# A change to a kernel

A Trainium2 kernel in raw Bass. Each change is traced through the code before it is run; then its result is given, and at the end why.

## The inputs

From the reference program:

~~~python
D_MODEL = 1024
BATCH = 1
SEQ = 512
DEPTH = 2
RG_WIDTH = D_MODEL // 2
RG_BLOCKS = 8
RG_BLOCK = RG_WIDTH // RG_BLOCKS
CONV_WIDTH = 4
RG_C = 8.0
GLA_HEADS = 4
GLA_VDIM = D_MODEL // 2
GLA_KDIM = GLA_VDIM // 2
GLA_HK = GLA_KDIM // GLA_HEADS
GLA_HV = GLA_VDIM // GLA_HEADS
GLA_LOWRANK = 16
GLA_GATE_TAU = 16.0
GLA_CHUNK = 64
EVEN_IN = 2 * RG_WIDTH + 2 * GLA_KDIM + 2 * GLA_VDIM + GLA_LOWRANK
MIX_WIDTH = RG_WIDTH + GLA_VDIM
FOX_HEADS = 16
FOX_HD = D_MODEL // FOX_HEADS
FOX_BLOCK = 128
ODD_IN = 4 * D_MODEL + FOX_HEADS
D_FF = 4 * D_MODEL
N_EVEN = (DEPTH + 1) // 2
N_ODD = DEPTH // 2
ALPHA = (2 * DEPTH) ** 0.25
BETA = (8 * DEPTH) ** -0.25
LN_EPS = 1e-5
RMS_EPS = 1e-6
HEAD_DIM = 64
ATTN_SCALE = HEAD_DIM ** -0.5
ROPE_THETA = 10000.0
Q_BLOCK = 128
NEG_INF = -1e30
NORM_EPS = 1e-6
A_HEADS = D_MODEL // (4 * HEAD_DIM)
A_KV_HEADS = max(1, A_HEADS // 2)
A_WINDOW = 128
B_HEADS = D_MODEL // (4 * HEAD_DIM)
B_KV_HEADS = 1
CMP_STRIDE = 16
SLC_LEN = 64
def setup_inputs(seed=0):
    out = dict(first_inputs(seed))
    for name, value in second_inputs(seed + 1).items():
        if name != "x":
            out[name + "_2"] = value
    return out
def setup_inputs(seed=0):
    import zlib
    import numpy as np
    out = dict(_drawn_inputs(seed))
    spreads = {}
    factors = {'ev_conv_b': 3.51,
     'ev_rg_ba': 54.325,
     'ev_rg_bx': 37.568,
     'ev_gla_w_up': 3.088,
     'ev_gla_b_up': 8.0,
     'ev_gla_norm_g': 6.621,
     'od_b_f': 37.488,
     'od_q_norm_g': 8.0,
     'od_k_norm_g': 8.0,
     'mlp_b1': 3.945,
     'mlp_b2': 2.772,
     'ada_b_2': 3.769,
     'attn_sinks_2': 8.0,
     'cmp_k_w1_2': 4.316,
     'cmp_k_w2_2': 4.387,
     'cmp_pe_k_2': 8.0,
     'cmp_pe_v_2': 8.0,
     'gdn_norm_2': 2.7}
    for name, (base, spread) in spreads.items():
        noise = np.random.default_rng([zlib.crc32(name.encode()), seed]).standard_normal(out[name].shape)
        drawn = base * np.exp(spread * noise) if base else spread * noise
        out[name] = jnp.asarray(drawn.astype(out[name].dtype))
    for name, factor in factors.items():
        out[name] = (out[name] * factor).astype(out[name].dtype)
    return out
~~~

## The kernel

This version passes the check below. Parts that the changes do not touch are left out, as marked.

~~~python
import collections
import numpy as np
import concourse.bass as bass
from concourse import mybir
from concourse.alu_op_type import AluOpType as ALU
P = 128
D = 1024
T = 512
KT = D // P
NTB = T // P
RING = 4
NSPLIT = 3
# ... lines 13 to 28 left out
N_CMP = T // 16 - 1
GH = 4
# ... lines 31 to 35 left out
        self.at, self.n = {}, 0
        for name, width in items:
            self.at[name] = (self.n, width)
            self.n += width
CONST = Columns([("ident", 128), ("ones", 128), ("mean", 128), ("mean4", 128), ("one64", 128), ("mean64", 128), ("tri", 128),
# ... lines 41 to 104 left out
    pk, pn = -k % D, -n % P
# ... lines 106 to 114 left out
        part = w[a:a + per].transpose(1, 0, 2).reshape(P, -1)
# ... lines 116 to 120 left out
        panels = panels_of(np.asarray(w))
        per = len(panels) // len(keys)
        assert per * len(keys) == len(panels), keys
        for n, key in enumerate(keys):
# ... lines 125 to 133 left out
        for half in range(2):
# ... lines 135 to 158 left out
    for half in range(2):
# ... lines 160 to 182 left out
    for key in panel_keys():
# ... lines 184 to 209 left out
def panel_keys():
    def with_ada(panels, a, b):
        out, n = [], len(panels)
        for i, key in enumerate(panels):
# ... lines 214 to 218 left out
        for half in range(2):
# ... lines 220 to 235 left out
    keys = []
    for n in range(4):
        keys += [("ada", 2 * n), ("ada", 2 * n + 8), ("ada", 2 * n + 1), ("ada", 2 * n + 9), ("xr", n)]
    keys += [("q", 0), ("rg",), ("zl",), ("q", 1), ("k", 0), ("k", 1)]
# ... lines 240 to 247 stand in the diff
    return keys
# ... lines 249 to 256 left out
    def step(self, name, by=1):
        sem = self.sem(name)
        self.value[name] += by
        return sem, by
    def mark(self, name, *event, by=1):
        sem = self.sem(name)
        self.value[name] += by
        self.also(name, *event)
        return sem, by
    def also(self, name, *event):
        assert event not in self.made, event
        self.made[event] = (name, self.value[name])
    def last(self, name):
        return self.sem(name), self.value[name]
    def at(self, *event):
        if not self.table:
            return self.sem("unknown"), 1
        name, value = self.table[event]
        return self.sem(name), value
def build(nc, io, table):
    ev = Ledger(nc, table)
    at, mark, step, last = ev.at, ev.mark, ev.step, ev.last
    v, s, g, pe, sp = nc.vector, nc.scalar, nc.gpsimd, nc.tensor, nc.sync
    B = [nc.alloc_psum_tensor(f"bank{k}", [P, 512], F32) for k in range(8)]
    KEYS = panel_keys()
    PANELS = {}
    for n, key in enumerate(KEYS):
# ... lines 284 to 289 left out
    U = sb("work", [P, KT, T])
    UHI = sb_alias("in_high", nc.sbuf_base, [P, KT, T], F32R)
    ULO = sb("in_low", [P, KT, T], F32R)
    U2 = sb_alias("work_2", nc.sbuf_base, [P, KT, T], F32)
    M = sb("mixer_out", [P, KT, T])
    H = sb("hidden", [P, 32, T])
    HSPLIT = sb_alias("hidden_split", nc.sbuf_base, [P, 2, HALF, T], F32R)
    ring = sb("weight_ring", [P, RING, KT * P])
    WHI = sb("weights_high", [P, NSPLIT, KT * P], F32R)
    W2HI = sb_alias("work_3", nc.sbuf_base, [P, NSPLIT, KT * P], F32)
    WLO = sb("weights_low", [P, NSPLIT, KT * P], F32R)
# ... lines 301 to 307 left out
    COL = sb("columns", [P, 256])
# ... lines 309 to 311 left out
    def const(name, rows=P):
        c, w = CONST.at[name]
        return C[0:rows, c:c + w]
# ... lines 315 to 321 left out
    ident, ones = const("ident"), const("ones")
# ... lines 323 to 328 left out
    blk = lambda b: slice(b * P, b * P + P)
    chunk = lambda c: slice(c * 64, c * 64 + 64)
    r4 = lambda ap: ap.rearrange("p (b c) -> p b c", b=NTB)
    over = lambda ap: ap.rearrange("p (a c) -> p a c", a=1).broadcast_to([P, 2 * NTB, 64])
    r8 = lambda ap: ap.rearrange("p (n c) -> p n c", n=2 * NTB)
    half = lambda z: slice(64 * z, 64 * z + 64)
# ... lines 335 to 337 left out
    u_split = lambda k: (UHI[:, k, :], ULO[:, k, :])
# ... lines 339 to 344 left out
    split_turn = {n: i for i, n in enumerate(split_panels)}
    ada_panels = {key[1]: n for n, key in enumerate(KEYS) if key[0] == "ada"}
    hyb_turn = lambda l: split_turn[PANELS[("hyb_out", l, 0)][0]]
    def ahead(key):
        turn = split_turn[PANELS[key][-1]]
        i = turn + NSPLIT - 1
        for l in range(L2):
            if turn < hyb_turn(l):
                i = min(i, hyb_turn(l))
        return split_panels[min(i, len(split_panels) - 1)] + 1
# ... lines 355 to 357 left out
    OG = [Q, Q + 1, K_, K_ + 1]
# ... lines 359 to 368 left out
    NF = H[0:FOX_H, 31, :]
# ... lines 370 to 375 stand in the diff
    tok = wide(AV, 3).rearrange("p (b c) -> p b c", b=NTB)
    av, vsw, sm = (tok[:, :, n * P:n * P + P] for n in range(3))
# ... lines 378 to 383 stand in the diff
    kcmp, vcmp = H[:, CMP, 0:N_CMP], H[0:N_CMP, CMP, 64:128]
# ... lines 385 to 387 left out
    UT, KDEC = 4, 8
    PMB, ATL, XM, XTM, PM, KBG, VBT, EG = range(8)
# ... lines 390 to 394 left out
    gw = lambda e, n: ulo(n) if e == 0 else U[:, n, :]
    ga = lambda h: (B[0], B[6])[h % 2]
    gb_ = lambda h: (B[1], B[7])[h % 2]
# ... lines 398 to 400 left out
    qk = lambda l, h: split_tile(l, 1, h)
    wt = lambda l, h: split_tile(l, 2, h)
    pk = lambda e, n: U2[:, n, 256 * e:256 * e + 256]
    pkb = lambda e, n, z, b: U2[half(z), n, 256 * e + 64 * b:256 * e + 64 * b + 64]
    level_pair = lambda k: M[:, 4 + k % 2, :]
    level_block = lambda e, k, z, b: M[half(z), 4 + k % 2, 256 * e + 64 * b:256 * e + 64 * b + 64]
    out64 = lambda bank, z, b: bank[half(z), 64 * b:64 * b + 64]
    lev = const("levels")
    heads = lambda n: ulo(n).rearrange("p (h e) -> p h e", h=GH)
    state = (heads(4), heads(6))
    v_new = (heads(5), heads(7))
    decay = glast.rearrange("p (h c) -> p h c", h=GH)
    def fox_items():
        items = []
        for hp in range(KT):
# ... lines 416 to 425 left out
        items = []
        add, mul, c0 = const("cmp_add"), const("cmp_mul"), CONST.at["band"][0]
        for hp in range(2):
# ... lines 429 to 438 left out
        for hp in range(2):
# ... lines 440 to 469 left out
    STEPS = {(1 + n // 2, n % 2): what for n, what in enumerate(delta_steps())}
# ... lines 471 to 476 left out
    B_of = lambda key: bank_of[key]
    def rope_raw(key):
        return H[:, BQ + key[2], :] if key[0] == "bq" else TMP[:, 0, 0:T]
    def hidden_ready(event, n, k, a=0):
        return (*event, a + n - 2) if k == 0 else (*event, a + n - 1) if k == n - 1 else None
    def tensor_program():
# ... lines 483 to 486 left out
        def gemm_bank(key):
            turns.append(key)
            bank_of[key] = B[len(turns) % 2]
            if len(turns) > 2:
                pe.wait_ge(*at("evicted", turns[-3]))
            return bank_of[key]
# ... lines 493 to 505 left out
        def gemm(key, x, ktiles=KT, ready=None):
            bank = gemm_bank(key)
            k = 0
            for n in PANELS[key]:
                z = split_turn[n] % NSPLIT
                pe.wait_ge(*at("low", n))
                for j in range(min(KT, ktiles - k)):
                    if ready is not None and ready(k) is not None:
                        pe.wait_ge(*at(*ready(k)))
                    cols = slice(j * P, j * P + P)
                    high, low = x(k)
                    pe.matmul(bank[:, :], WHI[:, z, cols], high, start=(k == 0), stop=False)
                    pe.matmul(bank[:, :], WHI[:, z, cols], low, start=False, stop=False)
                    ins = pe.matmul(bank[:, :], WLO[:, z, cols], high, start=False, stop=(k == ktiles - 1))
# ... lines 520 to 525 stand in the diff
                pe.wait_ge(*at("low", n))
            for k in range(KT + 2):
                between(k)
                for bank, n, j in zip(banks, used, (k, k - 2)):
# ... lines 530 to 533 left out
                    z, cols = split_turn[n] % NSPLIT, slice(j * P, j * P + P)
                    high, low = x(j)
                    pe.matmul(bank[:, :], WHI[:, z, cols], high, start=(j == 0), stop=False)
                    pe.matmul(bank[:, :], WHI[:, z, cols], low, start=False, stop=False)
                    ins = pe.matmul(bank[:, :], WLO[:, z, cols], high, start=False, stop=(j == KT - 1))
# ... lines 539 to 546 stand in the diff
                for j in range(i * per, min(KT, (i + 1) * per)):
                    cols = slice((j - i * per) * width, (j - i * per + 1) * width)
                    for b in range(NTB):
                        out = banks[b][:, 0:width]
                        pe.matmul(out, UHI[:, j, blk(b)], WHI[:, z, cols], start=(j == 0), stop=False)
                        pe.matmul(out, UHI[:, j, blk(b)], WLO[:, z, cols], start=False, stop=False)
                        ins = pe.matmul(out, ULO[:, j, blk(b)], WHI[:, z, cols], start=False, stop=(j == KT - 1))
                ins.then_inc(*mark("panels_used", "used", n))
            ev.also("panels_used", *event)
# ... lines 556 to 597 left out
        def project(key, i, ready, first=0):
# ... lines 599 to 706 left out
        def paired_attention(name, items, probs, turn_banks, slots, begin, fill, out_free):
            n = len(items) // 2
            for d in range(slots):
                if d < n:
                    begin(d)
# ... lines 712 to 730 stand in the diff
                    pair = [(items[i], PT[0:min(P, items[i]["width"]), i % 2, :]) for i in (2 * d - 4, 2 * d - 3)]
# ... lines 732 to 734 left out
                    for c in range(m):
                        for it, turned in pair:
# ... lines 737 to 742 stand in the diff
                    if 1 <= d <= n:
                        i = 2 * d - 2 + z
                        w, bank = items[i]["width"], turn_banks[i % len(turn_banks)]
# ... lines 746 to 752 left out
        def fox():
            gemm(("fl",), u_split, ready=lambda k: ("norm_out", "ln", 1, k))
            gemm_tok(("fv", 0), 4, 2, 512, ("fv", 0), B[4:8])
            def norm(hp, z):
                bank = gemm_bank(("fnorm", hp, z))
# ... lines 758 to 780 stand in the diff
                    if d == 0:
# ... lines 782 to 903 left out
        def attention_and_delta(l):
            def begin(d):
                if d == 0:
                    pe.wait_ge(*at("cmp_done", l))
# ... lines 908 to 913 stand in the diff
                    ins.then_inc(*mark("tensor_gdn", "gdn_norm", l, h))
# ... lines 915 to 918 left out
        def delta_step(l, name, *which):
            if name == "rows":
# ... lines 921 to 927 stand in the diff
                            ins = pe.matmul(out64(gb_(h), z, NTB * n + b), c4(x)[:, b, h:h + 1].broadcast_to([P, 64]),
                                            ident[:, half(z)], start=True, stop=True)
                ins.then_inc(*mark("tensor_gdn", "gdn_rows", l, h))
            elif name == "tok":
# ... lines 932 to 934 left out
# ... lines 935 to 941 stand in the diff
                e = h % 2
                pe.wait_ge(*at("gdn_kbg", l, h))
                pe.wait_ge(*at("gdn_kdec", l, h))
# ... lines 945 to 950 left out
# ... lines 951 to 961 stand in the diff
                hs, k = which
                pe.wait_ge(*at("gdn_mask", l, hs, k))
                for h in hs:
# ... lines 965 to 987 stand in the diff
                    pe.wait_ge(*at("gdn_pc", l, h, 5))
                for turn_ in range(2):
# ... lines 990 to 994 left out
            elif name == "uw":
                hs, turn_ = which
                if turn_ == 0:
                    for h in hs:
                        pe.wait_ge(*at("gdn_xtm_k", l, h, 5))
# ... lines 1000 to 1045 stand in the diff
        gemm_pair([("even_out", 0), ("even_out", 1)], u_split, lambda k: ("even_low", k),
# ... lines 1047 to 1061 left out
    def vector_program():
# ... lines 1063 to 1075 left out
        def prepare(upto):
            nonlocal prepared
            while prepared < upto:
                n = prepared
                prepared += 1
                if KEYS[n][0] == "ada":
                    modulation(n, KEYS[n][1])
                elif n in split_turn:
                    low(n)
# ... lines 1085 to 1186 left out
        def norm_split(event, gain, shift, root, ready=None):
# ... lines 1188 to 1362 left out
        def paired_attention(name, items, probs, turn_banks, slots, bias, fill, end):
            n, sem = len(items) // 2, "vector_attention"
            for d in range(slots):
# ... lines 1366 to 1399 left out
                if 1 <= d <= n:
                    i = 2 * d - 1
                    w, bank = items[i]["width"], turn_banks[i % len(turn_banks)]
                    rows, cols = min(P, w), P * -(-w // P)
# ... lines 1404 to 1407 left out
        def fox():
# ... lines 1409 to 1411 left out
            softplus_neg(sem, H[0:FOX_H, 30, :], z, tmp, "fl")
# ... lines 1413 to 1416 left out
            def normed(hp, z):
                dst = fox_tile(hp, z)
                v.wait_ge(*at("fox_rms", hp, z))
                v.scalar_tensor_tensor(dst, dst, QG if z == 0 else vec1("fox_kg"), H[:, 9, :], ALU.mult,
# ... lines 1421 to 1431 stand in the diff
                v.wait_ge(*at("bias_landed", 2 * hp + e))
                v.tensor_tensor(part, part, const("causal"), ALU.add).then_inc(*step("vector_attention"))
                v.wait_ge(*last("vector_attention"))
# ... lines 1435 to 1444 stand in the diff
            def end(d):
                if d % 4 == 3:
                    hp = d // 4
                    v.wait_ge(*at("fox", "product", d))
# ... lines 1449 to 1510 left out
            softplus_neg(sem, gc, gcol, gl, ("gcol", l))
# ... lines 1512 to 1514 left out
                    *(mark(sem, "gcol", l) if b == NTB - 1 else step(sem)))
# ... lines 1516 to 1564 left out
            def fill(d, part):
                if d == 0:
                    delta_columns(l, part)
                if (d, part) in STEPS:
                    delta_step(l, *STEPS[d, part])
                if (d, part) == (HYB_SLOTS - 2, 0):
                    gated_half(l, 1)
                if d == HYB_SLOTS - 1:
                    for h in (2 * part, 2 * part + 1):
                        v.wait_ge(*at("gdn_rms", l, h))
                        v.tensor_tensor(M[:, 4 + h, :], M[:, 4 + h, :], ulo(4 + h), ALU.mult).then_inc(
                            *mark("vector_gdn", "gdn_mix", l, h))
                    for h in (2 * part, 2 * part + 1):
                        input_low(4 + h, M[:, 4 + h, :], ("hyb_high", l, 4 + h), ("hyb_low", l, 4 + h))
# ... lines 1579 to 1585 left out
        def delta_columns(l, part):
            sem = "vector_gdn"
            if part == 0:
# ... lines 1589 to 1593 left out
                v.scalar_tensor_tensor(crow, lnq, -0.5, gc, ALU.mult, ALU.add).then_inc(*step(sem))
                v.wait_ge(*last(sem))
                v.scalar_tensor_tensor(ngc, lnk, -0.5, gc, ALU.mult, ALU.subtract).then_inc(*step(sem))
                v.wait_ge(*last(sem))
                v.tensor_tensor(gle, gl, ngc, ALU.add).then_inc(*mark(sem, "gdn_exponents", l))
            else:
# ... lines 1600 to 1605 stand in the diff
            def level(hs, k):
# ... lines 1607 to 1613 stand in the diff
            if name == "rows":
# ... lines 1615 to 1623 left out
            elif name == "tok":
                h, = which
                e = h % 2
# ... lines 1627 to 1633 stand in the diff
                v.wait_ge(*at("gdn_kk", l, h))
                v.tensor_tensor(pk(e, ATL), ga(h)[:, 0:256], pk(e, PMB), ALU.mult).then_inc(*step(sem))
                if e == 0:
                    inner(e, h)
                else:
# ... lines 1639 to 1647 stand in the diff
            elif name == "p":
# ... lines 1649 to 1663 left out
            elif name == "last":
                v.wait_ge(*at("gdn_last", l, which[0]))
                for e, h in enumerate(which[0]):
                    v.tensor_tensor(pk(e, XTM), pk(e, XTM), gb_(h)[:, 0:256], ALU.subtract).then_inc(
                        *mark(sem, "gdn_xtm_k", l, h, 5))
            elif name == "uw":
                if which == ((2, 3), 1):
                    v.wait_ge(*at("gdn_w", l, (2, 3)))
# ... lines 1672 to 1681 stand in the diff
                                    ALU.mult).then_inc(*step(sem))
# ... lines 1683 to 1686 left out
            elif name == "kv":
                c, = which
# ... lines 1689 to 1696 stand in the diff
        scales = V1[:, c0:c0 + 96].rearrange("p (s x) -> p s x", x=24)[:, :, 8:24]
        v.tensor_scalar(scales, scales, 1.0, None, ALU.add).then_inc(*step("modulations"))
        scales = V1[:, c0 + 96:c0 + 192].rearrange("p (s x) -> p s x", x=24)[:, :, 8:16]
        v.tensor_scalar(scales, scales, 1.0, None, ALU.add).then_inc(*step("modulations"))
# ... lines 1701 to 1727 left out
    def scalar_program():
# ... lines 1729 to 1735 left out
        def prepare(upto):
            nonlocal prepared
            while prepared < upto:
                n = prepared
                prepared += 1
                if n in split_turn:
                    high(n)
        def evict(key, dst, func=ACT.Copy, view=lambda z: z, **kw):
# ... lines 1744 to 1763 left out
        def inv_sqrt(sem, bank, eps, out, event, scale=1.0, key=None):
# ... lines 1765 to 1926 left out
            def root(h):
                s.wait_ge(*at("gla_norm", h))
                inv_sqrt(sem, B[2 + h], 1e-6, H[:, IT + h, :], ("gla_rms", h), scale=1.0 / P)
# ... lines 1930 to 1967 left out
        def fox():
# ... lines 1969 to 1973 left out
            softplus(sem, z, tmp, "fl")
            evict_blocks(("fv", 0), ("fv", 0, 3), B[4:8], lambda b: H[:, 12 + 2 * b, :], 512, ("fv_out", 0))
            def raw(hp, z):
                key, tile = ("fk" if z else "fq", hp), fox_tile(hp, z)
                evict(key, tile)
                s.wait_ge(*at("evicted", key))
                s.activation(H[:, 8 + 2 * z, :], tile, ACT.Square).then_inc(*mark(sem, "fox_square", hp, z))
            def root(hp, z):
                s.wait_ge(*at("fox_mean", hp, z))
                if z:
                    s.wait_ge(*at("fox_q", hp))
                elif hp:
                    s.wait_ge(*at("fox_k", hp - 1))
                inv_sqrt(sem, B_of(("fnorm", hp, z)), 1e-6, H[:, 9, :], ("fox_rms", hp, z), key=("fnorm", hp, z))
            def gate(hp):
                gt = fox_tile(hp, 2)
                if hp > 1:
                    s.wait_ge(*at("fox_mix", hp - 2))
                evict(("fg", hp), gt, ACT.Exp, scale=-1.0)
                s.wait_ge(*at("evicted", ("fg", hp)))
                s.activation(gt, gt, ACT.Ln, bias=1.0).then_inc(*step(sem))
# ... lines 1995 to 2016 stand in the diff
# ... lines 2017 to 2047 left out
                s.activation(H[64:P, high_, :], M[64:P, src, :], ACT.Copy).then_inc(*mark(sem, "swapped", l, event))
# ... lines 2049 to 2079 left out
            softplus(sem, gcol, gl, ("gcol", l))
# ... lines 2081 to 2152 left out
            def fill(d, part):
                if (d, part) == (0, 0):
                    s.wait_ge(*at("gdn_exponents", l))
                    s.activation(glast, B[7][:, 32:64], ACT.Exp).then_inc(*step("scalar_gdn"))
                    s.activation(brow, COL[:, 64:80], ACT.Exp, scale=0.5).then_inc(*step("scalar_gdn"))
                    s.activation(gle, gle, ACT.Exp).then_inc(*step("scalar_gdn"))
                    s.activation(bege, bege, ACT.Exp).then_inc(*mark("scalar_gdn", "gdn_exp", l))
                if (d, part) in STEPS:
                    delta_step(l, *STEPS[d, part])
                for h in NORM_HEADS.get((d, part), ()):
                    s.wait_ge(*at("gdn_norm", l, h))
                    inv_sqrt("scalar_gdn", norm_bank(h), 1e-6, ulo(4 + h), ("gdn_rms", l, h), scale=1.0 / P)
                for h in {(HYB_SLOTS - 1, 0): (0, 1), (HYB_SLOTS - 1, 1): (2, 3)}.get((d, part), ()):
                    input_high(4 + h, M[:, 4 + h, :], ("gdn_mix", l, h), ("hyb_high", l, 4 + h))
# ... lines 2167 to 2172 left out
        def delta_step(l, name, *which):
            sem = "scalar_gdn"
            if name == "rows":
# ... lines 2176 to 2178 left out
                s.activation(gw(e, EG), ga(h)[:, :], ACT.Exp).then_inc(*mark(sem, "gdn_eg", l, h))
                s.wait_ge(*at("gdn_decay", l, h))
                s.activation(pk(e, PM), pk(e, PM), ACT.Exp).then_inc(*mark(sem, "gdn_pm", l, h))
            elif name == "tok":
# ... lines 2183 to 2194 stand in the diff
                    s.activation(pk(e, XM), ga(h)[:, 0:256], ACT.Copy).then_inc(*mark(sem, "gdn_xm", l, h, 1))
            elif name == "p":
                hs, k = which
                s.wait_ge(*at("gdn_p", l, hs, k))
                for e, h in enumerate(hs):
                    s.activation(pk(e, PM), gb_(h)[:, 0:256], ACT.Copy).then_inc(*mark(sem, "gdn_pc", l, h, k))
            elif name == "uw":
                hs, turn_ = which
                s.wait_ge(*at("gdn_w" if turn_ else "gdn_w_half", l, hs))
                for h in hs:
                    if turn_:
                        s.activation(wt(l, h), gb_(h)[:, :], ACT.Copy).then_inc(*mark(sem, "gdn_uw", l, h))
                    else:
                        s.activation(H[:, UT + h, :], ga(h)[:, :], ACT.Copy).then_inc(*step(sem))
# ... lines 2209 to 2211 left out
                    input_high(c - 1, M[:, c - 1, :], ("hyb_mix", l, c - 1), ("hyb_high", l, c - 1))
# ... lines 2213 to 2220 stand in the diff
                    s.activation(U[:, 4:8, cols], M[:, 4:8, cols], ACT.Square).then_inc(*mark(sem, "gdn_square", l, c // 4))
# ... lines 2222 to 2274 left out
        for n, key in enumerate(KEYS):
# ... lines 2276 to 2324 left out
~~~

## The check

Each version is built for the chip and then run in the instruction-level simulator with its race detector on. The run must end, and the outputs must be finite and agree with the reference within bounds. A version can fail by a data race, a semaphore race, a deadlock, NaN or inf, wrong values, a read of memory that it has not written, or a refusal by the build. The simulator fills memory that was never written with NaN and refuses most reads of bytes that still belong to an earlier tile.

## Change 1, to the kernel above

~~~diff
--- before.py
+++ after.py
@@ -240,8 +240,9 @@
     keys += with_ada([("v", n) for n in range(4)] + [(n, m) for n in ("yr", "gg") for m in range(4)], 16, 24)
     keys += with_ada([("even_out", m) for m in range(KT)], 24, 40)
     keys += with_ada(mlp(0), 40, 96)
-    keys += [("fl",)] + [("fv", 0, n) for n in range(4)] + [("fq", 0)] + [("fv", 1, n) for n in range(4)]
-    keys += [("fk", 0), ("fg", 0)] + [(n, hp) for hp in range(1, KT) for n in ("fq", "fk", "fg")]
+    keys += [("fl",)] + [("fv", 0, n) for n in range(4)] + [("fq", 0), ("fk", 0)] + [("fv", 1, n) for n in range(4)]
+    for hp in range(KT):
+        keys += [("fq", hp + 1), ("fk", hp + 1), ("fg", hp)] if hp < KT - 1 else [("fg", hp)]
     keys += [("fox_out", m) for m in range(KT)]
     keys += with_ada(mlp(1), 96, 160)
     keys += mixer(0) + with_ada(ffn(0), 160, 192) + mixer(1) + ffn(1)
@@ -370,6 +371,7 @@
     QG = COL[:, 80:81]
     fox_tile = lambda hp, z: H[:, 4 * (hp % 2) + z, :]
     fox_bias = lambda hd: H[:, 20 + hd % 4, :]
+    FOX_FILL = ((("fq", 0, 0, 7),), (("fq", 0, 7, 8), ("fk", 0, 0, 4)), (("fk", 0, 4, 8),), (("fg", -1, 0, 8),))
     FOX_PROBS = [PB[:, 0, :], PB[:, 1, :], PB[:, 2, :], H[:, 24, :]]
     AK, KC, VC, KSW, XK = 4, 5, 6, 7, 30
     AQ, BQ, BQR, AV, VSW, SM, CMP, KS2, KW2, AK2 = 16, 18, 20, 22, 23, 24, 25, 26, 27, 28
@@ -378,6 +380,10 @@
     SMC = COL[:, 128:256]
     beta, gcol, gc, gl, bege, gle, lnq, lnk = (SMC[:, z * 16:z * 16 + 16] for z in range(8))
     ngc, brow, crow = gc, gl, lnq
+    beta_s, bege_s, gle_s = gcol, lnk, COL[:, 64:80]
+    scan_kv = lambda h: (B[1], B[0])[h % 2][:, 256 + P * (h // 2):256 + P * (h // 2) + P]
+    scan_o = lambda h: B[6 + h % 2][:, 64 * (h // 2):64 * (h // 2) + 64]
+    of_head = lambda h, ap, swapped: swapped if h % 2 else ap
     c4 = lambda ap: ap.rearrange("p (b h) -> p b h", b=NTB)
     xw = lambda ap: ap.rearrange("p (j n) -> p j n", j=16)
     hid = PT[:, 1, 0:4 * 32].rearrange("p (w m n) -> p w m n", w=2, m=2)
@@ -520,6 +526,22 @@
                     k += 1
                 ins.then_inc(*mark("panels_used", "used", n))
             ev.also("panels_used", "gemm", key)
+        def gemm_some(key, a, b):
+            bank = gemm_bank(key) if a == 0 else B_of(key)
+            n, = PANELS[key]
+            z = split_turn[n] % NSPLIT
+            if a == 0:
+                pe.wait_ge(*at("low", n))
+            for j in range(a, b):
+                cols = slice(j * P, j * P + P)
+                high, low = u_split(j)
+                pe.matmul(bank[:, :], WHI[:, z, cols], high, start=(j == 0), stop=False)
+                pe.matmul(bank[:, :], WHI[:, z, cols], low, start=False, stop=False)
+                ins = pe.matmul(bank[:, :], WLO[:, z, cols], high, start=False, stop=(j == KT - 1))
+            if b == KT:
+                ins.then_inc(*mark("panels_used", "used", n))
+                ev.also("panels_used", "gemm", key)
+            return ins
         def gemm_pair(keys, x, ready, between=lambda k: None):
             banks, used = [gemm_bank(key) for key in keys], [PANELS[key][0] for key in keys]
             for n in used:
@@ -539,8 +561,9 @@
                     if j == KT - 1:
                         ins.then_inc(*mark("panels_used", "used", n))
                         ev.also("panels_used", "gemm", keys[used.index(n)])
-        def gemm_tok(name, panels, per, width, event, banks):
+        def gemm_tok(name, panels, per, width, event, banks, between=lambda i: None):
             for i in range(panels):
+                between(i)
                 n, = PANELS[(*name, i)]
                 z = split_turn[n] % NSPLIT
                 pe.wait_ge(*at("low", n))
@@ -712,19 +735,13 @@
                     for z in range(2):
                         if d:
                             pe.wait_ge(*at(*name, "max", 2 * d - 2 + z))
-                    if items[2 * d]["width"] < 64:
-                        for z in range(2):
-                            it, w = items[2 * d + z], items[2 * d + z]["width"]
-                            pe.matmul(B[2 + z][0:64, 0:w], it["q"][:, 0:64], it["k"], start=True, stop=True)
-                        for z in range(2):
-                            it, w = items[2 * d + z], items[2 * d + z]["width"]
-                            pe.matmul(B[2 + z][64:P, 0:w], it["q"][:, 64:P], it["k"], start=True, stop=True).then_inc(
-                                *mark("tensor_attention", *name, "scores", 2 * d + z))
-                    else:
-                        for z in range(2):
-                            it, w = items[2 * d + z], items[2 * d + z]["width"]
-                            pe.matmul(B[2 + z][:, 0:w], it["q"], it["k"], start=True, stop=True).then_inc(
-                                *mark("tensor_attention", *name, "scores", 2 * d + z))
+                    for z in range(2):
+                        it, w = items[2 * d + z], items[2 * d + z]["width"]
+                        pe.matmul(B[2 + z][0:64, 0:w], it["q"][:, 0:64], it["k"], start=True, stop=True)
+                    for z in range(2):
+                        it, w = items[2 * d + z], items[2 * d + z]["width"]
+                        pe.matmul(B[2 + z][64:P, 0:w], it["q"][:, 64:P], it["k"], start=True, stop=True).then_inc(
+                            *mark("tensor_attention", *name, "scores", 2 * d + z))
                 fill(d, 0)
                 if 2 <= d <= n + 1:
                     out_free(d - 2)
@@ -737,6 +754,7 @@
                             ins = pe.matmul(it["out"], it["v"][c], turned[:, blk(c)], start=it["start"] and c == 0,
                                             stop=it["stop"] and c == m - 1, skip_group_check=True)
                     ins.then_inc(*mark("tensor_attention", *name, "product", d - 2))
+                fill(d, "behind the product")
                 for z in range(2):
                     if z:
                         fill(d, 1)
@@ -758,23 +776,27 @@
                 pe.wait_ge(*at("fox_square", hp, z))
                 ins = pe.matmul(bank[:, :], const("mean64"), H[:, 8 + 2 * z, :], start=True, stop=True)
                 ins.then_inc(*mark("tensor_fox", "fox_mean", hp, z))
+            def first_norms(i):
+                if i == 2:
+                    norm(0, 0)
+                    norm(0, 1)
             gemm(("fq", 0), u_split)
+            gemm(("fk", 0), u_split)
             pe.wait_ge(*at("fv_out", 0, NTB - 1))
-            gemm_tok(("fv", 1), 4, 2, 512, ("fv", 1), B[4:8])
-            norm(0, 0)
-            gemm(("fk", 0), u_split)
-            gemm(("fg", 0), u_split)
-            norm(0, 1)
+            gemm_tok(("fv", 1), 4, 2, 512, ("fv", 1), B[4:8], first_norms)
             def begin(d):
                 if d % 4 == 0:
                     pe.wait_ge(*at("fox_k", d // 4))
             def fill(d, part):
                 hp, r = d // 4 + 1, d % 4
-                if hp >= KT:
-                    return
-                if part == 0 and r < 3:
-                    gemm((("fq", "fk", "fg")[r], hp), u_split)
-                if part == 1 and r in (1, 2):
+                if part == 0 and hp < KT:
+                    for name, of, a, b in FOX_FILL[r]:
+                        gemm_some((name, hp + of), a, b)
+                if part == 0 and hp == KT:
+                    ins = gemm_some(("fg", KT - 1), 2 * r, 2 * r + 2)
+                    if r < 3:
+                        ins.then_inc(*mark("tensor_fox", "fox_input_free", r))
+                if part == 1 and r in (1, 2) and hp < KT:
                     norm(hp, r - 1)
             def out_free(d):
                 if d % 4 == 0:
@@ -908,6 +930,8 @@
             def fill(d, part):
                 if (d, part) in STEPS:
                     delta_step(l, *STEPS[d, part])
+                if part == "behind the product" and STEPS.get((d, 0), ("",))[0] == "scan":
+                    delta_step(l, "decayed", STEPS[d, 0][1])
                 for h in NORM_HEADS.get((d, part), ()):
                     pe.wait_ge(*at("gdn_square", l, 1))
                     ins = pe.matmul(norm_bank(h)[:, :], ones, U[:, 4 + h, :], start=True, stop=True)
@@ -921,7 +945,9 @@
                 h, = which
                 pe.wait_ge(*(at("gdn_cols", l) if h < 2 else at("gdn_uw", l, h - 2)))
                 for b in range(NTB):
-                    pe.matmul(ga(h)[:, blk(b)], c4(crow)[:, b, h:h + 1].broadcast_to([P, P]), ident, start=True, stop=True)
+                    for y in range(2):
+                        pe.matmul(ga(h)[half(y), blk(b)], c4(crow)[:, b, h:h + 1].broadcast_to([P, 64]), ident,
+                                  start=True, stop=True)
                 for n, x in enumerate((brow, crow)):
                     for b in range(NTB):
                         for z in range(2):
@@ -935,7 +961,12 @@
                 pe.wait_ge(*at("gdn_pmb", l, h))
                 for bank, src in ((ga(h), 4 + h), (gb_(h), 8 + h)):
                     for b in range(NTB):
-                        ins = pe.transpose(bank[:, blk(b)], H[:, src, blk(b)], ident)
+                        if h % 2 == 0:
+                            ins = pe.transpose(bank[:, blk(b)], H[:, src, blk(b)], ident)
+                            continue
+                        for z in range(2):
+                            ins = pe.matmul(bank[half(1 - z), blk(b)], H[:, src, chunk(2 * b + z)], ident,
+                                            start=True, stop=True)
                 ins.then_inc(*mark("tensor_gdn", "gdn_tok", l, h))
             elif name == "kk":
                 h, = which
@@ -951,11 +982,10 @@
             elif name == "xt":
                 for h in which[0]:
                     pe.wait_ge(*at("gdn_xtm", l, h))
-                for turn_ in range(2):
-                    for b in range(NTB):
+                for b in range(NTB):
+                    for z in range(2):
                         for e, h in enumerate(which[0]):
-                            z = turn_ ^ e
-                            ins = pe.matmul(out64(ga(h), z, b), pkb(e, XTM, z, b), const("ident64")[half(z), :],
+                            ins = pe.matmul(out64(ga(h), z, b), pkb(e, XTM, z ^ e, b), const("ident64")[half(z ^ e), :],
                                             start=True, stop=True)
                 ins.then_inc(*mark("tensor_gdn", "gdn_xt", l, which[0]))
             elif name == "p":
@@ -965,23 +995,22 @@
                     pe.wait_ge(*at("gdn_xm", l, h, k))
                     if k > 1:
                         pe.wait_ge(*at("gdn_xtm_k", l, h, k - 1))
-                for turn_ in range(2):
-                    for b in range(NTB):
+                for b in range(NTB):
+                    for z in range(2):
                         for e, h in enumerate(hs):
-                            z = turn_ ^ e
-                            ins = pe.matmul(out64(gb_(h), z, b), level_block(e, k, z, b), pkb(e, XM, z, b),
+                            ins = pe.matmul(out64(gb_(h), z ^ e, b), level_block(e, k, z, b), pkb(e, XM, z, b),
                                             start=True, stop=True)
                 ins.then_inc(*mark("tensor_gdn", "gdn_p", l, hs, k))
             elif name == "q":
                 h, k = which
                 e = h % 2
                 pe.wait_ge(*at("gdn_pc", l, h, k))
-                for turn_ in range(2):
-                    for b in range(NTB):
-                        z = turn_
-                        pe.matmul(out64(ga(h), z, b), pkb(e, XTM, z, b), pkb(e, PM, z, b), start=True, stop=True)
-                        z = 1 - turn_
-                        ins = pe.matmul(out64(gb_(h), z, b), pkb(e, PM, z, b), pkb(e, XTM, z, b), start=True, stop=True)
+                order = [(z, b) for b in range(NTB) for z in range(2)] if e else [(z, b) for z in range(2) for b in range(NTB)]
+                for z, b in order:
+                    w = z ^ e
+                    pe.matmul(out64(ga(h), z, b), pkb(e, XTM, w, b), pkb(e, PM, w, b), start=True, stop=True)
+                    w = 1 - w
+                    ins = pe.matmul(out64(gb_(h), w, b), pkb(e, PM, w, b), pkb(e, XTM, w, b), start=True, stop=True)
                 ins.then_inc(*mark("tensor_gdn", "gdn_q", l, h, k))
             elif name == "last":
                 for h in which[0]:
@@ -1000,46 +1029,48 @@
                     for half_ in range(2):
                         for b in range(NTB):
                             for e, h in enumerate(hs):
-                                z = half_ ^ e
-                                pe.matmul(ga(h)[half(z), blk(b)], pkb(e, XTM, z, b), gw(e, VBT)[half(z), blk(b)],
+                                w = half_ ^ e
+                                pe.matmul(ga(half_)[half(w), blk(b)], pkb(e, XTM, w, b), gw(e, VBT)[half(w), blk(b)],
                                           start=True, stop=True)
                 else:
                     pe.wait_ge(*at("gdn_w_half", l, hs))
                 for b in range(NTB):
                     for y in range(2):
                         for e, h in enumerate(hs):
-                            z = turn_ ^ e
-                            ins = pe.matmul(gb_(h)[half(y), chunk(2 * b + z)], gw(e, KBG)[half(z), chunk(2 * b + y)],
-                                            pkb(e, XTM, z, b), start=True, stop=True)
+                            w = turn_ ^ e
+                            ins = pe.matmul(gb_(h)[half(y), chunk(2 * b + turn_)], gw(e, KBG)[half(w), chunk(2 * b + y)],
+                                            pkb(e, XTM, w, b), start=True, stop=True)
                 ins.then_inc(*mark("tensor_gdn", "gdn_w" if turn_ else "gdn_w_half", l, hs))
             elif name == "scan":
                 c, = which
-                o, ck, ST2, bo = 64 * (c % 2), chunk(c), state[c % 2], B[6 + c % 2]
                 pe.wait_ge(*at("scan_state", l, c))
                 if c == 0:
                     pe.wait_ge(*at("gdn_uw", l, 3))
                 for h in range(GH):
-                    ins = pe.matmul(B[0][o:o + 64, h * P:h * P + P], wt(l, h)[:, ck], ST2[:, h, :], start=True, stop=True)
+                    ins = pe.matmul(B[0][half(c % 2 ^ h % 2), blk(h // 2)], wt(l, h)[:, chunk(c)], state[c % 2][:, h, :],
+                                    start=True, stop=True)
                 ins.then_inc(*mark("tensor_gdn", "scan_w", l, c))
-                if c > 1:
-                    pe.wait_ge(*at("scan_out", l, c - 2))
+            elif name == "decayed":
+                c, = which
+                if c:
+                    pe.wait_ge(*at("scan_out", l, c - 1))
                 for h in range(GH):
                     for z in range(2):
-                        pe.matmul(bo[half(z), h * 64:h * 64 + 64], ST2[:, h, half(z)], H[:, h, ck], start=(h == 0),
+                        pe.matmul(scan_o(h)[half(z), :], state[c % 2][:, h, half(z)], H[:, h, chunk(c)], start=(h < 2),
                                   stop=False, skip_group_check=True)
             elif name == "kv":
                 c, = which
-                b, o, ck, VN, bo = c // 2, 64 * (c % 2), chunk(c), v_new[c % 2], B[6 + c % 2]
+                b, VN = c // 2, v_new[c % 2]
+                pairs = [(h, c % 2 ^ h % 2, y) for m in range(2) for y in range(2) for h in (2 * m, 2 * m + 1)]
                 pe.wait_ge(*at("scan_vnew", l, c))
                 if c < 7:
-                    for h in range(GH):
-                        ins = pe.matmul(B[1][:, h * P:h * P + P], H[o:o + 64, KDEC + h, blk(b)], VN[o:o + 64, h, :],
+                    for h, w, y in pairs:
+                        ins = pe.matmul(scan_kv(h)[half(y), :], H[half(w), KDEC + h, chunk(2 * b + y)], VN[half(w), h // 2, :],
                                         start=True, stop=True)
                     ins.then_inc(*mark("tensor_gdn", "scan_kv", l, c))
-                for h in range(GH):
-                    for z in range(2):
-                        ins = pe.matmul(bo[half(z), h * 64:h * 64 + 64], VN[o:o + 64, h, half(z)],
-                                        qk(l, h)[o:o + 64, 64 * b:64 * b + 64], start=False, stop=True, skip_group_check=True)
+                for h, w, y in pairs:
+                    ins = pe.matmul(scan_o(h)[half(y), :], VN[half(w), h // 2, half(y)],
+                                    qk(l, h)[half(w), 64 * b:64 * b + 64], start=False, stop=True, skip_group_check=True)
                 ins.then_inc(*mark("tensor_gdn", "scan_o", l, c))
         pe.wait_ge(*at("loads"))
         even()
@@ -1421,11 +1452,11 @@
                                        ALU.mult).then_inc(*mark(sem, "fox_q" if z == 0 else "fox_k", hp))
             prepare(ahead(("fv", 0, 3)))
             prepare(ahead(("fq", 0)))
+            prepare(ahead(("fk", 0)))
+            prepare(ahead(("fv", 1, 1)))
+            normed(0, 0)
+            normed(0, 1)
             prepare(ahead(("fv", 1, 3)))
-            normed(0, 0)
-            prepare(ahead(("fk", 0)))
-            prepare(ahead(("fg", 0)))
-            normed(0, 1)
             def bias(i):
                 hp, b, e = i // 8, NTB - 1 - (i % 8) // 2, i % 2
                 part = fox_bias(2 * hp + e)[:, blk(b)]
@@ -1435,10 +1466,12 @@
             def fill(d, part):
                 hp, r = d // 4 + 1, d % 4
                 if hp < KT:
-                    if part == 0 and r < 3:
-                        prepare(ahead((("fq", "fk", "fg")[r], hp)))
+                    if part == 0 and r != 2:
+                        prepare(ahead((("fq", hp), ("fk", hp), None, ("fg", hp - 1))[r]))
                     if part == 1 and r in (1, 2):
                         normed(hp, r - 1)
+                elif part == 0 and r == 0:
+                    prepare(ahead(("fg", KT - 1)))
                 elif hp == KT and part == 1 and r < 3:
                     for k in (2 * r, 2 * r + 1):
                         input_low(k, M[:, k, :], ("fox_high", k), ("fox_low", k))
@@ -1600,6 +1633,11 @@
                 v.wait_ge(*at("gdn_exp", l))
                 v.tensor_tensor(bege, bege, beta, ALU.mult).then_inc(*step(sem))
                 v.tensor_tensor(brow, brow, beta, ALU.mult).then_inc(*mark(sem, "gdn_cols", l))
+                v.wait_ge(*last(sem))
+                for swapped, ap in ((beta_s, beta), (gle_s, gle), (bege_s, bege)):
+                    for z in range(2):
+                        ins = v.tensor_copy(swapped[half(1 - z), :], ap[half(z), :])
+                        ins.then_inc(*(mark(sem, "gdn_swapped", l) if swapped is bege_s and z else step(sem)))
         def delta_step(l, name, *which):
             sem = "vector_gdn"
             col = lambda a, h: c4(a)[:, :, h:h + 1].broadcast_to([P, NTB, P])
@@ -1607,7 +1645,12 @@
                 v.tensor_tensor(r8(level_pair(k)), r8(U2[:, ATL, :]), over(lev[:, k * 64:(k + 1) * 64]), ALU.mult).then_inc(
                     *mark(sem, "gdn_mask", l, hs, k))
             def inner(e, h):
-                v.tensor_tensor(qk(l, h)[:, 0:256], gb_(h)[:, 0:256], pk(e, PM), ALU.mult).then_inc(*step(sem))
+                if e == 0:
+                    v.tensor_tensor(qk(l, h)[:, 0:256], gb_(h)[:, 0:256], pk(e, PM), ALU.mult).then_inc(*step(sem))
+                    return
+                for z in range(2):
+                    v.tensor_tensor(qk(l, h)[half(1 - z), 0:256], gb_(h)[half(z), 0:256], pk(e, PM)[half(z), :],
+                                    ALU.mult).then_inc(*step(sem))
             def with_beta(e, h):
                 v.wait_ge(*at("gdn_pm", l, h))
                 v.tensor_tensor(pk(e, PMB), pk(e, PM), gb_(h)[:, 0:256], ALU.mult).then_inc(*mark(sem, "gdn_pmb", l, h))
@@ -1627,7 +1670,9 @@
                 if e == 0:
                     with_beta(1, h + 1)
                 v.wait_ge(*at("gdn_tok", l, h))
-                v.tensor_tensor(r4(gw(e, KBG)), r4(ga(h)[:, :]), col(bege, h), ALU.mult).then_inc(*mark(sem, "gdn_kbg", l, h))
+                v.wait_ge(*at("gdn_swapped", l))
+                v.tensor_tensor(r4(gw(e, KBG)), r4(ga(h)[:, :]), col(of_head(h, bege, bege_s), h), ALU.mult).then_inc(
+                    *mark(sem, "gdn_kbg", l, h))
             elif name == "kk":
                 h, = which
                 e = h % 2
@@ -1639,9 +1684,13 @@
                     v.wait_ge(*last(sem))
                     v.tensor_tensor(r8(U2[:, XM, :]), r8(U2[:, ATL, :]), over(lev[:, 0:64]), ALU.mult).then_inc(*step(sem))
                     v.wait_ge(*last(sem))
-                    v.tensor_tensor(r8(U2[:, XTM, :]), over(const("ident64")), r8(U2[:, XM, :]), ALU.subtract).then_inc(
-                        *mark(sem, "gdn_xtm", l, h))
-                    ev.also(sem, "gdn_xtm", l, h - 1)
+                    one = const("ident64").rearrange("p (a c) -> p a c", a=1)
+                    v.tensor_tensor(r4(pk(0, XTM)), one.broadcast_to([P, NTB, 64]), r4(pk(0, XM)), ALU.subtract).then_inc(
+                        *mark(sem, "gdn_xtm", l, h - 1))
+                    for z in range(2):
+                        ins = v.tensor_tensor(r4(pk(1, XTM))[half(1 - z), :, :], one[half(z), :, :].broadcast_to([64, NTB, 64]),
+                                              r4(pk(1, XM))[half(z), :, :], ALU.subtract)
+                        ins.then_inc(*(mark(sem, "gdn_xtm", l, h) if z else step(sem)))
                     inner(e, h)
             elif name == "xt":
                 level(which[0], 1)
@@ -1672,10 +1721,10 @@
                     v.memset(state[0], 0.0).then_inc(*mark(sem, "scan_state", l, 0))
             elif name == "scan":
                 c, = which
-                b, o, VN = c // 2, 64 * (c % 2), v_new[c % 2]
+                b, VN = c // 2, v_new[c % 2]
                 v.wait_ge(*at("scan_w", l, c))
-                v.tensor_tensor(VN[o:o + 64, :, :], H[o:o + 64, UT:UT + GH, blk(b)],
-                                B[0][o:o + 64, :].rearrange("p (h e) -> p h e", h=GH), ALU.subtract).then_inc(
+                v.tensor_tensor(VN[:, 0:2, :], H[:, UT + c % 2:UT + GH:2, blk(b)],
+                                B[0][:, 0:256].rearrange("p (m e) -> p m e", m=2), ALU.subtract).then_inc(
                                     *mark(sem, "scan_vnew", l, c))
                 if c < 7:
                     v.tensor_tensor(state[(c + 1) % 2], state[c % 2], decay[:, :, c:c + 1].broadcast_to([P, GH, P]),
@@ -1689,8 +1738,10 @@
                 if c < 7:
                     after_c = state[(c + 1) % 2]
                     v.wait_ge(*at("scan_kv", l, c))
-                    v.tensor_tensor(after_c, after_c, B[1][:, :].rearrange("p (h e) -> p h e", h=GH), ALU.add).then_inc(
-                        *mark(sem, "scan_state", l, c + 1))
+                    for e in range(2):
+                        ins = v.tensor_tensor(after_c[:, e::2, :], after_c[:, e::2, :],
+                                              (B[1], B[0])[e][:, 256:512].rearrange("p (m e) -> p m e", m=2), ALU.add)
+                        ins.then_inc(*(mark(sem, "scan_state", l, c + 1) if e else step(sem)))
                     v.wait_ge(*last(sem))
         v.wait_ge(*at("vec1"))
         c0 = VEC1.at["ada_b"][0]
@@ -1995,22 +2046,30 @@
                 s.wait_ge(*last(sem))
                 s.activation(gt, gt, ACT.Exp, scale=-1.0).then_inc(*mark(sem, "fox_gate", hp))
             raw(0, 0)
+            raw(0, 1)
+            prepare(ahead(("fv", 1, 1)))
+            root(0, 0)
+            root(0, 1)
             evict_blocks(("fv", 1), ("fv", 1, 3), B[4:8], lambda b: H[:, 13 + 2 * b, :], 512, ("fv_out", 1))
-            root(0, 0)
-            raw(0, 1)
-            gate(0)
-            root(0, 1)
             def fill(d, part):
                 hp, r = d // 4 + 1, d % 4
+                if part == 0 and r == 3 and hp <= KT:
+                    gate(hp - 1)
                 if hp < KT:
                     if part == 0:
-                        if r < 2:
-                            raw(hp, r)
+                        if r == 0:
+                            prepare(ahead(("fq", hp)))
+                        elif r == 1:
+                            raw(hp, 0)
+                            prepare(ahead(("fk", hp)))
                         elif r == 2:
-                            gate(hp)
+                            raw(hp, 1)
                     elif r in (1, 2):
                         root(hp, r - 1)
                 elif hp == KT and part == 0 and r < 3:
+                    if r == 0:
+                        prepare(ahead(("fg", KT - 1)))
+                    s.wait_ge(*at("fox_input_free", r))
                     for k in (2 * r, 2 * r + 1):
                         input_high(k, M[:, k, :], ("fox_mix", k), ("fox_high", k))
             paired_attention(("fox",), fox_items(), FOX_PROBS, [B[4], B[5]], FOX_SLOTS, fill, lambda d: None)
@@ -2183,12 +2242,14 @@
                 h, = which
                 e = h % 2
                 s.wait_ge(*at("gdn_tok", l, h))
-                for dst, bank, scale in ((gw(e, VBT), gb_(h), beta), (H[:, KDEC + h, :], ga(h), gle)):
-                    if scale is gle:
+                s.wait_ge(*at("gdn_swapped", l))
+                for n, dst, bank, scale in ((0, gw(e, VBT), gb_(h), of_head(h, beta, beta_s)),
+                                            (1, H[:, KDEC + h, :], ga(h), of_head(h, gle, gle_s))):
+                    if n:
                         s.wait_ge(*at("gdn_kbg", l, h))
                     for b in range(NTB):
                         ins = s.activation(dst[:, blk(b)], bank[:, blk(b)], ACT.Copy, scale=c4(scale)[:, b, h:h + 1])
-                        ins.then_inc(*(mark(sem, "gdn_kdec", l, h) if scale is gle and b == NTB - 1 else step(sem)))
+                        ins.then_inc(*(mark(sem, "gdn_kdec", l, h) if n and b == NTB - 1 else step(sem)))
             elif name == "xt":
                 s.wait_ge(*at("gdn_xt", l, which[0]))
                 for e, h in enumerate(which[0]):
@@ -2213,8 +2274,10 @@
             elif name == "kv":
                 c, = which
                 s.wait_ge(*at("scan_o", l, c))
-                s.activation(M[:, 4:8, chunk(c)], B[6 + c % 2][:, 0:256].rearrange("p (h t) -> p h t", h=GH),
-                             ACT.Copy).then_inc(*mark(sem, "scan_out", l, c))
+                for e in range(2):
+                    ins = s.activation(M[:, 4 + e:8:2, chunk(c)], B[6 + e][:, 0:P].rearrange("p (m t) -> p m t", m=2),
+                                       ACT.Copy)
+                    ins.then_inc(*(mark(sem, "scan_out", l, c) if e else step(sem)))
                 if c in (3, 7):
                     cols = cols_half(c // 4)
                     s.wait_ge(*last(sem))
~~~

### Trace

1. Hunks in order.
- Panel keys: fk(hp+1) follows fq(hp+1), and fg(hp) moves behind both.
- FOX_FILL splits fq 7+1 and fk 4+4. beta_s, bege_s and gle_s alias gcol, lnk and COL[:, 64:80]. scan_kv sits in B[1]/B[0] columns 256:512, scan_o in B[6]/B[7].
- gemm_some is a partial gemm. gemm_tok gains a `between` hook.
- Score matmuls are always two 64-column halves into B[2], B[3]. A new fill part "behind the product" appears.
- Fox on PE: norms move inside fv1, and the last fg is spread over four slots with "fox_input_free".
- Delta on PE: rows halved, odd heads with swapped partition halves in tok, xt, p, q, uw, scan, kv, and a new step "decayed".
- Vector: prepare order, swap copies ("gdn_swapped"), half-swapped inner and XTM, new scan and kv views.
- Scalar: prepare order, gate moved to r == 3, swapped scales, two scan_out copies.

2. gemm_bank turns. The bank is `B[len(turns) % 2]`, after a wait on "evicted" of turns[-3]. The order is fq0, fk0, fnorm00, fnorm01, fq1, fk1, fnorm(1,0), fnorm(1,1), fg0, fq2. fq1 is open from r0 to r1 with no other turn between. fk1 takes bank Y at r1 part 0. fnorm(1,0) takes X at r1 part 1 and waits for evicted fq1, made by `raw(hp, 0)` at scalar r1. fnorm(1,1) takes Y at r2 part 1, after fk1 closed at r2 part 0 and evicted fk1. fg0 waits on root(1,0), and fq2 on root(1,1). For hp == KT, fg7 has turns[-3] = fnorm(7,1) and turns[-2] = fg6, so fq-less order still alternates. No open group loses its bank.

3. U against the last fg. fg7 reads u_split(2r), u_split(2r+1) in slot r. Scalar writes `input_high(k)` for the same k only after "fox_input_free" r, and input_low names ("fox_high", k). Tiles 6 and 7 are rewritten in lines left out.

4. Halved scores. z = 0 and 1 use row halves for heads e = 0, 1 and go to B[2] and B[3], so each bank sees one row tile. The wait on "max" before them is kept.

5. Row tiles in the delta steps. The Trainium skill, PSUM page, says two TensorE writes from different row tiles into one bank at once collide, and software must order them. In xt, ga(h) always gets output half z from row half z ^ e. In p, gb_(h) gets output half z ^ e from row half z. Each quadrant pair has a single row tile. In uw, ga(half_) gets output half w from row half w, and gb_(h) gets row w = turn_ ^ e, with "gdn_w_half" between turns. In kv, scan_kv(h) and scan_o(h) pick the bank by h % 2, and w = c % 2 ^ h % 2 is constant per bank. In q, gb_ pairs w with w. For ga with e = 1, output z comes from row z ^ 1, again one row tile per quadrant pair.

6. Layout of odd heads. Tok for odd h: lhsT `H[:, src, chunk(2b+z)]` is [128, 64], times ident gives [64 tokens, 128] on half(1 - z). KBG, VBT and KDEC are therefore swapped, and scaled by swapped columns. XTM of e = 1 is written swapped. xt reads half z ^ e and yields natural XM. p uses level and XM natural and writes PM swapped. q takes swapped XTM and PM: the ga output is natural, and the gb output stays on w. "last" and the middle of "p" on vector are left out or unchanged and work elementwise on matching layouts.

7. uw and scan indices. With hs = (0, 1): ga(0) holds chunk 2b, with head 0 on half 0 and head 1 on half 1; ga(1) holds chunk 2b+1, with head 0 on half 1. Scalar copies ga(h) to UT + h, so UT + c % 2 + 2m holds the pair m for chunk parity c % 2, and head h lies on half c % 2 ^ h % 2. That matches `B[0][half(c % 2 ^ h % 2), blk(h // 2)]` and `H[:, UT + c % 2:UT + GH:2, blk(b)]`. Is ga(half_) overwritten early? Both banks were written in turn 0 before as well. In kv, `chunk(2 * b + y)` picks features half y of KDEC, and the state add maps after_c[:, e::2] to (B[1], B[0])[e].

8. B[0] shared by scan and kv. scan_w(c) writes columns 0:256, and vector reads them before "scan_vnew", which kv waits for. Vector's add from B[0][256:512] precedes "scan_state" c+1, which the next scan waits for. Both directions are ordered.

9. scan_o accumulation. In "decayed", h = 0, 1 use start=True per half of B[6], B[7]; h = 2, 3 find the bits clear and overwrite, and kv accumulates. Both banks are now used by every chunk, and the wait tightens to "scan_out" c - 1, marked on the second scalar copy. For c = 0, scan has waited on "gdn_uw" 3, the last read of B[7]. Whether norm_bank for NORM_HEADS touches B[6] or B[7] mid-group is decided in lines left out.

10. Swap copies, operands. Each has one SBUF input with 64 partitions, from 0 or 64 to the other half. The two-input ops keep both SBUF inputs on the same half(z): `one[half(z)]` with XM half z. In inner the second input is PSUM. This meets the VectorE page's rule of the Trainium skill on equal start partitions.

11. Alias gle_s = COL[:, 64:80]. Scalar reads it in `s.activation(brow, COL[:, 64:80], ...)` before marking "gdn_exp". Vector waits for "gdn_exp" before the copies. The next layer's writer is left out, far after tok.

12. Alias bege_s = lnk. lnk is read by the ngc op in part 0 on vector, followed by `v.wait_ge(*last(sem))`. Whether bege is formed from it sits in left-out lines before "gdn_exponents" or earlier, so it precedes the overwrite through "gdn_exp". PE rows reads crow and brow only, neither overwritten.

13. Alias beta_s = gcol. gcol is consumed by softplus and the cumulative sum leading to gc, and gc is read in part 0. The overwrite comes after "gdn_exp", downstream of those. Readers of gcol in later steps are not among the printed lines.

14. Same-engine order on vector. `v.wait_ge(*last(sem))` after "gdn_cols" covers the bege write before the copy. The XTM ops follow a wait on XM. In kv, a final `last(sem)` wait stands, and the decay multiply precedes it; its wait is in lines left out. Readers of the swapped columns both wait on "gdn_swapped".

15. Gate timing. gate(hp-1) at r == 3 rewrites fox_tile(hp-1, 2) after "fox_mix" hp-3... with the argument g = hp-1 the wait is "fox_mix" g-2, the same tile parity. `end(d)` at d % 4 == 3 follows product d, made in PE slot d+2, later than gate in scalar slot d. No cycle forms. The split slots with NSPLIT = 3: vector prepares up to fv1,1 plus two before normed; those lows need fq0, fk0, fv1,0 used, all before norm at i == 2. Scalar's prepare after `raw(0, 1)` needs the same, and norm needs only the squares already issued.

16. Weighing. No printed line shows an unordered access, a cycle or a wrong index. The riskiest new accesses are the overwrites of gcol, lnk and COL[:, 64:80], closed by `v.wait_ge(*at("gdn_exp", l))`, and the reuse of B[6]/B[7] per chunk, closed by the "scan_out" c - 1 wait. The remaining risk lies in the new fill part and in the race detector's view of q's order. The version should pass.

Verdict before the run: it passes the check (chance of passing: 66 in 100).

### Result

The version passed the check. It also gave the right result on a Trainium2 chip.

## Why change 1 passed

A near version failed with a data race:

~~~text
PsumBankConflict: PSUM bank conflict (core 0): PE WRITE(bank6) and the earlier Activation READ(bank6) both use PSUM bank 6, partitions 0-31, and nothing orders them: the earlier instruction is Activation instruction #1031 and engine PE is only synchronized with Activation instructions through #1030.
Prior Instruction I-23262 : ACT Activation wait:S[tensor_gdn]>=49 out=[dt.float32@mixer_out_set+2048:[[4096, 128], [1024, 2], [1, 64]]] in=[dt.float32@bank6_set:[[512, 128], [1, 128]], 0, 1, 0] func=ActivationFunctionType.Copy  update:S[scalar_gdn]++1
[cut]
~~~

From that version to this one (the hunks that bear on the fault; 3 others are left out):

~~~diff
--- before.py
+++ after.py
@@ -383,5 +383,5 @@
     beta_s, bege_s, gle_s = gcol, lnk, COL[:, 64:80]
     scan_kv = lambda h: (B[1], B[0])[h % 2][:, 256 + P * (h // 2):256 + P * (h // 2) + P]
-    scan_o = lambda c, h: B[6 + h % 2][:, P * (c % 2) + 64 * (h // 2):P * (c % 2) + 64 * (h // 2) + 64]
+    scan_o = lambda h: B[6 + h % 2][:, 64 * (h // 2):64 * (h // 2) + 64]
     of_head = lambda h, ap, swapped: swapped if h % 2 else ap
     c4 = lambda ap: ap.rearrange("p (b h) -> p b h", b=NTB)
@@ -1041,16 +1044,18 @@
             elif name == "scan":
                 c, = which
-                ck, ST2 = chunk(c), state[c % 2]
                 pe.wait_ge(*at("scan_state", l, c))
                 if c == 0:
                     pe.wait_ge(*at("gdn_uw", l, 3))
                 for h in range(GH):
-                    ins = pe.matmul(B[0][half(c % 2 ^ h % 2), blk(h // 2)], wt(l, h)[:, ck], ST2[:, h, :], start=True, stop=True)
+                    ins = pe.matmul(B[0][half(c % 2 ^ h % 2), blk(h // 2)], wt(l, h)[:, chunk(c)], state[c % 2][:, h, :],
+                                    start=True, stop=True)
                 ins.then_inc(*mark("tensor_gdn", "scan_w", l, c))
-                if c > 1:
-                    pe.wait_ge(*at("scan_out", l, c - 2))
+            elif name == "decayed":
+                c, = which
+                if c:
+                    pe.wait_ge(*at("scan_out", l, c - 1))
                 for h in range(GH):
                     for z in range(2):
-                        pe.matmul(scan_o(c, h)[half(z), :], ST2[:, h, half(z)], H[:, h, ck], start=(h < 2),
+                        pe.matmul(scan_o(h)[half(z), :], state[c % 2][:, h, half(z)], H[:, h, chunk(c)], start=(h < 2),
                                   stop=False, skip_group_check=True)
             elif name == "kv":
@@ -2271,5 +2276,5 @@
                 s.wait_ge(*at("scan_o", l, c))
                 for e in range(2):
-                    ins = s.activation(M[:, 4 + e:8:2, chunk(c)], B[6 + e][:, blk(c % 2)].rearrange("p (m t) -> p m t", m=2),
+                    ins = s.activation(M[:, 4 + e:8:2, chunk(c)], B[6 + e][:, 0:P].rearrange("p (m t) -> p m t", m=2),
                                        ACT.Copy)
                     ins.then_inc(*(mark(sem, "scan_out", l, c) if e else step(sem)))
~~~

The weakest place is the reuse of B[6] and B[7] in the scan. `scan_o = lambda h: B[6 + h % 2][...]` picks the bank by head, so every chunk writes both banks, while scalar copies the previous chunk out of them. The closing line is `pe.wait_ge(*at("scan_out", l, c - 1))` under `if c:` in "decayed". "scan_out" is marked on the copy with e = 1, the second of the two scalar copies, and the kv matmuls of chunk c follow "decayed" on PE.

The near version alternated chunks by columns, `P * (c % 2)`, inside the same banks and kept the wait on `c - 2`. PE could then write bank 6 for chunk c while scalar still read chunk c - 1 through `B[6 + e][:, blk(c % 2)]`. The message names that read, I-23262 from bank6_set into mixer_out_set. Its output offset 2048 is tile 4 of `M` at column 0, so this is the copy of chunk 0 with e = 0. The PE instruction is cut from the message. In the printed lines, the `scan_o(c, h)` matmuls of chunk 1 write bank 6 with no wait on "scan_out", because `if c > 1:` skips chunk 1.

The deciding rule is in the Trainium skill, PSUM page: two engines on one bank and quadrant collide even at different columns. The message agrees; such a collision on a chip is not run here. The original kernel was safe with `c - 2` because `bo = B[6 + c % 2]` gave alternate chunks different banks.

The trace in hindsight. Step 9 decided it: both banks serve every chunk, closed by "scan_out" c - 1.

Step 10 is false in "In inner the second input is PSUM": the PSUM operand `gb_(h)[half(z), 0:256]` is the first input, and `pk(e, PM)[half(z), :]` is the second. The op still has only one SBUF input, so the conclusion stands.

Steps 3, 6, 9 (norm_bank), 11 to 14 rested on left-out lines. The pass settles, for the checker, the alias overwrites, the new fill part and the order in q; the chip run gave right values.

To carry over. When a change makes successive chunks share a PSUM bank, check that the PE write waits for the other engine's latest read of that bank and quadrant; separate columns do not replace the wait.
